# A change to a kernel

A Trainium2 kernel in raw Bass. Each change is traced through the code before it is run; then its result is given, and at the end why.

## The inputs

From the reference program:

~~~python
D_MODEL = 1024
BATCH = 1
SEQ = 256
DEPTH = 2
HEAD_DIM = 64
N_MOBA_HEADS = D_MODEL // (2 * HEAD_DIM)
N_DSA_HEADS = D_MODEL // (2 * HEAD_DIM)
MOBA_WIDTH = N_MOBA_HEADS * HEAD_DIM
DSA_WIDTH = N_DSA_HEADS * HEAD_DIM
MIX_WIDTH = MOBA_WIDTH + DSA_WIDTH
ROPE_THETA = 500000.0
ROPE_DIM = HEAD_DIM // 4
MOBA_BLOCK = 256
MOBA_TOPK = 3
MOBA_Q_CHUNK = 32
N_IDX_HEADS = 8
IDX_DIM = 64
DSA_TOPK = 256
DSA_Q_CHUNK = 64
D_FF = 2816
CONV_WIDTH = 3
NORM_EPS = 1e-6
N_MOD = 6
PROJ_WIDTH = 3 * MOBA_WIDTH + 3 * DSA_WIDTH + N_IDX_HEADS * IDX_DIM + IDX_DIM + N_IDX_HEADS
D_MIX = D_MODEL
S5_WIDTH = D_MIX // 2
S5_GROUP_CH = 16
S5_GROUPS = S5_WIDTH // S5_GROUP_CH
S5_STATE = 64
S5_CHUNK = 128
GLA_WIDTH = D_MIX - S5_WIDTH
GLA_HEADS = 4
GLA_DK = GLA_WIDTH // 2
GLA_HEAD_K = GLA_DK // GLA_HEADS
GLA_HEAD_V = GLA_WIDTH // GLA_HEADS
GLA_GATE_RANK = 16
GLA_GATE_TAU = 16.0
GLA_CHUNK = 64
IN_COLS = S5_WIDTH + 2 * GLA_DK + 2 * GLA_WIDTH + GLA_GATE_RANK
N_EXPERTS = 8
def setup_inputs(seed=0):
    out = dict(first_inputs(seed))
    for name, value in second_inputs(seed + 1).items():
        if name != "x":
            out[name + "_2"] = value
    return out
def setup_inputs(seed=0):
    import zlib
    import numpy as np
    out = dict(_drawn_inputs(seed))
    spreads = {}
    factors = {'g_post_mix': 3.225,
     'g_pre_ffn': 2.961,
     'b_conv': 3.409,
     'g_post_ffn': 4.053,
     'mod_b_2': 3.206,
     's5_lam_re_2': 64.0,
     's5_lam_im_2': 33.832,
     's5_log_dt_2': 35.912,
     's5_b_re_2': 35.408,
     's5_b_im_2': 54.616,
     's5_c_re_2': 43.696,
     's5_c_im_2': 38.544,
     's5_b_glu_2': 64.0,
     'gla_b_alpha_2': 8.0,
     'gla_head_gain_2': 5.808,
     'ln_mix_b_2': 2.721,
     'moe_b_router_2': 5.621,
     'ln_ffn_b_2': 2.839}
    for name, (base, spread) in spreads.items():
        noise = np.random.default_rng([zlib.crc32(name.encode()), seed]).standard_normal(out[name].shape)
        drawn = base * np.exp(spread * noise) if base else spread * noise
        out[name] = jnp.asarray(drawn.astype(out[name].dtype))
    for name, factor in factors.items():
        out[name] = (out[name] * factor).astype(out[name].dtype)
    return out
~~~

## The kernel

This version passes the check below. Parts that the changes do not touch are left out, as marked.

~~~python
import math
import numpy as np
# ... lines 3 to 8 stand in the diff
AX = mybir.AxisListType
P = 128
D = 1024
S = 256
NT = S // P
KD = D // P
LAYERS = 4
NMOD = 6
# ... lines 17 to 22 left out
FF = (2816, 2816, 3584, 3584)
NE = 8
CW = 256
SLOTS = 7
REGION = 20224
# ... lines 28 to 33 stand in the diff
LEVELS = [64, 32, 16, 8, 4, 2, 1, 0]
GROUPS = FF[3] // CW
CAP = P
# ... lines 37 to 52 left out
    key = np.arange(S)
# ... lines 54 to 74 left out
class Signals:
    def __init__(self, sems, known):
        self.sems, self.known = sems, known
        self.count, self.at, self.owner = {}, {}, {}
    def of(self, engine):
        return Done(self, engine)
    def until(self, *event):
        return self.sems[event[0]], self.known[event]
    def within(self, r, back, *event):
        name = event[0]
        each = self.known["each", name]
        return self.sems[name], r * each + max(self.known[event] - back * each, 0)
class Done:
    def __init__(self, signals, engine):
        self.signals, self.engine, self.last = signals, engine, None
    def begin(self):
        self.before = dict(self.signals.count)
# ... lines 92 to 94 left out
    def __call__(self, *event):
# ... lines 96 to 98 left out
        s.at[event] = s.count[name]
        self.last = (s.sems[name], s.count[name])
        return s.sems[name], 1
    def prev(self):
        return self.last
    def dma(self, *event):
        s, name = self.signals, event[0]
        assert event not in s.at, event
# ... lines 107 to 112 stand in the diff
    if l + 1 >= LAYERS:
        return []
    n, chunks = ffn_groups(l), NMOD * D // CW
    return list(range(chunks * g // n, chunks * (g + 1) // n))
def chunk_plan():
    plan = [(("ada", 0, q), ("mod_sum", 0, q)) for q in range(8)]
    for l in range(LAYERS):
# ... lines 120 to 129 left out
        for n in range(4):
            plan.append((("out", l, n), ("pe_used", "out", l, n)))
        for e in range(1):
            groups = ffn_groups(l)
            if l == 3:
# ... lines 135 to 141 stand in the diff
                    plan.append((("down", l, e, g - 1), ("pe_used", "down", l, e, g - 1)))
            plan.append((("down", l, e, groups - 1), ("pe_used", "down", l, e, groups - 1)))
    for e in ("first", "loop"):
        for g in range(GROUPS):
            for m in (0, 1):
                plan.append((("up", 3, e, g, m), ("moe_tile", "up", g, e)))
            if g:
                plan.append((("down", 3, e, g - 1), ("moe_used", "down", g - 1, e)))
        plan.append((("down", 3, e, GROUPS - 1), ("moe_used", "down", GROUPS - 1, e)))
    return plan
def program(nc, A, out, sems, known):
# ... lines 153 to 170 stand in the diff
    cos = sb("cos_sb", NT * 8).rearrange("p (t f) -> p t f", t=NT)
    sin = sb("sin_sb", NT * 8).rearrange("p (t f) -> p t f", t=NT)
    levels = sb("levels_sb", len(LEVELS) * P, U8).rearrange("p (n i) -> p n i", n=len(LEVELS))
# ... lines 174 to 180 stand in the diff
    c_act = sb("c_act", 2 * KD).rearrange("p (b k) -> p b k", b=2)
    s5p = sb("s5p", 2 * 5 * 16).rearrange("p (l v j) -> p l v j", l=2, v=5)
    s5t = sb("s5t", 12 * 16).rearrange("p (v j) -> p v j", v=12)
    stat = sb("stat", 64)
    minus_half = sb("minus_half", 4)
    w_alpha = sb("w_alpha", S)
    router = sb("router", KD * NE).rearrange("p (k e) -> p k e", k=KD)
# ... lines 188 to 194 stand in the diff
        def __call__(self, pattern, **sizes):
            n = math.prod(sizes.values())
            v = region[:, self.at:self.at + n]
            self.at += n
            assert self.at <= REGION, self.at
            names = " ".join(sizes)
            return v.rearrange(f"p ({names}) -> p {names}", **dict(list(sizes.items())[:-1])) if len(sizes) > 1 else v
# ... lines 202 to 220 left out
    eC = c2("", j=16, s=S)
    eS = c2("", j=16, s=S)
# ... lines 223 to 229 left out
    work_at = c2.at
    w5 = c2("", r=2, j=2, s=S)
    t5 = c2("", r=2, j=2, s=S)
    g5 = c2("", b=2, r=2, j=2, s=S)
# ... lines 234 to 244 stand in the diff
    gQ = cg("", b=2, n=512)
    gK = cg("", b=2, n=512)
# ... lines 247 to 265 left out
    psum = [nc.alloc_psum_tensor(f"bank{i}", [P, 512], F32)[:, :] for i in range(8)]
    bank_of = {}
# ... lines 268 to 271 left out
    def loaded(key, r=None):
        i = where[key]
        n = 16 * (i // SLOTS + 1)
        return sems[f"slot_loaded{i % SLOTS}"], n if r is None else r * (16 * 3 * GROUPS // SLOTS) + n
    def col(l, name, n=1, at=0):
        r = (PROW if l < 2 else PROW2)[name] + at
        b = 2 * l + r // P if l < 2 else 4 + l - 2
        return pcol[:, b, r % P:r % P + n]
    kinds = {"mod_w": "w_ada", "in": "w_in", "out": "w_out"}
    def source(key, turn=None):
        kind, l = key[0], key[1]
        li = l % 2
        if kind in ("ada", "in"):
            name = {("ada", 0): "w_ada", ("ada", 1): "mod_w_2", ("in", 0): "w_in", ("in", 1): "w_in_2"}[kind, l // 2]
            w = A[name][li]
            n = min(CW, w.shape[1] - key[2] * CW)
            return w[:, key[2] * CW:key[2] * CW + n].rearrange("(k p) n -> p k n", p=P), KD, n
        if kind == "glu":
            return A["s5_w_glu_2"][li].rearrange("(k p) n -> p k n", p=P), 4, 512
        if kind == "out":
            w = A["w_out" if l < 2 else "w_out_2"][li]
            return w[key[2] * 256:(key[2] + 1) * 256, :].rearrange("(k p) n -> p k n", p=P), 2, D
        e, g = key[2], key[3]
        if kind == "up":
            if l < 2:
                w = A[("w_up_act", "w_up_lin")[key[4]]][li]
            elif l == 2:
                w = A[("ffn_w_gate_2", "ffn_w_up_2")[key[4]]][0]
            else:
                w = A[("moe_w_gate_2", "moe_w_up_2")[key[4]]][0]
                w = w[0] if turn is None else w[bass.ds(turn, 1)].rearrange("e k n -> (e k) n")
            return w[:, g * CW:(g + 1) * CW].rearrange("(k p) n -> p k n", p=P), KD, CW
        w = A["w_down"][li] if l < 2 else A["ffn_w_down_2"][0] if l == 2 else A["moe_w_down_2"][0]
        if l == 3:
            w = w[0] if turn is None else w[bass.ds(turn, 1)].rearrange("e k n -> (e k) n")
        return w[g * CW:(g + 1) * CW, :].rearrange("(k p) n -> p k n", p=P), 2, D
# ... lines 308 to 313 stand in the diff
        return ("x_new", l - 1, "ffn") if l else ("x_loaded",)
    with nc.Block() as block:
        @block.tensor
        def _(pe):
# ... lines 318 to 320 left out
            def bank(key, freed, among=range(8)):
                b = among[turn[0] % len(among)]
                turn[0] += 1
                if user[b]:
                    pe.wait_ge(*until(*user[b]))
                user[b] = freed
                bank_of[key] = b
                return psum[b]
            def transposes(key, freed, pieces, among=range(8)):
# ... lines 330 to 332 left out
                m.then_inc(*done("pe_tile", *key))
            def mod_tile(l, q, among=range(8)):
                pe.wait_ge(*until("mod_sum", l, q))
                o = bank(("mod", l, q), ("mod_out", l, q), among)
                if q // 4 in (2, 5):
                    m = nc.tensor.matmul(o[:, 0:CW], ones, mod_acc[:, q % 4, :], start=True, stop=True)
                else:
                    for i in range(2):
                        m = nc.tensor.matmul(o[:, i:i + 1], mod_acc[:, q % 4, i * P:(i + 1) * P], ones[:, 0:1],
                                             start=True, stop=True)
                m.then_inc(*done("pe_tile", "mod", l, q))
# ... lines 344 to 352 left out
            def hT_ready(l, stage):
                pe.wait_ge(*until("hT", l, stage, 2))
                pe.wait_ge(*until("hTd", l, stage, 3))
# ... lines 356 to 365 left out
                m.then_inc(*done("pe_tile", *key))
# ... lines 367 to 377 left out
                m.then_inc(*done("pe_tile", *key))
# ... lines 379 to 398 left out
                        m.then_inc(*done("pe_tile", "idx", l, t, n))
            def attention(l):
                o = {}
                for u in range(len(UNITS1) + 2):
# ... lines 403 to 417 left out
                        m.then_inc(*done("pe_tile", "sc", l, u))
# ... lines 419 to 423 left out
                    if u >= 2:
# ... lines 425 to 434 left out
                        for i, h in enumerate(heads):
                            for kb in range(t + 1):
                                at = (i * (t + 1) + kb) * P
# ... lines 438 to 440 left out
                        m.then_inc(*done("pe_tile", "pv", l, u - 2))
# ... lines 442 to 447 left out
            def out_projection(l):
                tiles = [bank(("y", l, "mix", i), ("post", l, "mix", i), range(4, 8)) for i in range(4)]
                for n in range(4):
                    key = ("out", l, n)
                    pe.wait_ge(*loaded(key))
                    w = chunk(key)
                    for k in range(2):
                        kk = 2 * n + k
                        for i in range(4):
                            t, c = i // 2, i % 2
                            m = nc.tensor.matmul(tiles[i], hT[:, kk, t * P:(t + 1) * P], w[:, k, c * 512:(c + 1) * 512],
                                                 start=kk == 0, stop=kk == KD - 1, skip_group_check=True)
                    m.then_inc(*done("pe_used", *key))
# ... lines 461 to 492 stand in the diff
                    if user[b]:
                        pe.wait_ge(*until(*user[b]))
# ... lines 495 to 512 stand in the diff
                for n in (8, 0, 1, 2, 3):
# ... lines 514 to 525 left out
                m.then_inc(*done("pe_tile", "lg", l))
                def s5_in(u):
                    qq, i = u // 4, u % 4
                    for r in range(2):
# ... lines 530 to 534 left out
                        m.then_inc(*done("pe_tile", "bu", l, u, r))
# ... lines 536 to 553 left out
                    m.then_inc(*done("pe_tile", "s5o", l, u))
# ... lines 555 to 569 left out
                        m.then_inc(*done("pe_tile", *key))
# ... lines 571 to 583 left out
                    m.then_inc(*done("pe_tile", "glu", l, b))
# ... lines 585 to 591 left out
                    m.then_inc(*done("pe_tile", "off", l, par))
# ... lines 593 to 604 left out
                        m.then_inc(*done("pe_tile", "lv", l, n, par))
# ... lines 606 to 615 left out
                    m.then_inc(*done("pe_tile", "go", l, t))
# ... lines 617 to 645 left out
                    def up(g):
                        if g >= 2:
                            pe.wait_ge(*now("moe_vec", "h", g - 2))
                        elif r is not None:
                            pe.wait_ge(*within(r, 1, "moe_vec", "h", GROUPS - 2 + g, e))
                        if g == 0:
                            pe.wait_ge(*(until("moe_act", "xg", "start") if r is None else within(r, 1, "moe_act", "xg", e)))
                        o = up_b[g % 2]
                        for m in (0, 1):
                            key = ("up", 3, e, g, m)
                            pe.wait_ge(*loaded(key, r))
                            w = chunk(key)
                            for i in range(2):
                                at = (2 * m + i) * CAP
                                for k in range(KD):
                                    last = nc.tensor.matmul(o[:, at:at + CAP], w[:, k, i * P:(i + 1) * P], xg[:, k, :],
                                                            start=k == 0, stop=k == KD - 1)
                        last.then_inc(*done("moe_tile", "up", g, e))
                    def down(g):
                        key = ("down", 3, e, g)
                        pe.wait_ge(*loaded(key, r))
                        pe.wait_ge(*now("moe_vec", "h", g))
                        w = chunk(key)
                        for i in range(2):
                            for c in range(2):
                                last = nc.tensor.matmul(y_b[c], moe_h[:, g % 2, i, :], w[:, i, c * 512:(c + 1) * 512],
                                                        start=g + i == 0, stop=g == GROUPS - 1 and i == 1, skip_group_check=True)
                        last.then_inc(*done("moe_used", "down", g, e))
# ... lines 674 to 697 left out
                m.then_inc(*done("pe_tile", "places"))
# ... lines 699 to 719 left out
                    norm_tiles(l, "mix")
# ... lines 721 to 739 left out
                norm_tiles(l, "ffn")
# ... lines 741 to 751 left out
                    m.then_inc(*done("pe_tile", "router"))
# ... lines 753 to 756 left out
        def _(sp):
            body = where["up", 3, "loop", 0, 0]
            for i, (key, _) in enumerate(plan[:body]):
                if i >= SLOTS:
                    sp.wait_ge(*until(*plan[i - SLOTS][1]))
                src, _, _ = source(key)
                sp.dma_start(chunk(key), src).then_inc(sems[f"slot_loaded{i % SLOTS}"], 16)
            sp.wait_ge(*until("turns"))
            n = sp.value_load(turns[0:1, 0:1], min_val=NE - 1, max_val=TURNS - 1)
            with sp.Fori(0, n) as r:
                turn = sp.value_load(turns[0:1, bass.ds(r + 1, 1)], min_val=0, max_val=NE - 1)
                for c in range(3 * GROUPS):
                    key = plan[body + c][0]
                    src, _, _ = source(key, turn)
                    sp.wait_ge(*(within(r, 0, *plan[body + c - SLOTS][1]) if c >= SLOTS
                                 else within(r, 1, *plan[body + c - SLOTS + 3 * GROUPS][1])))
                    sp.dma_start(chunk(key), src).then_inc(sems[f"slot_loaded{(body + c) % SLOTS}"], 16)
            for i in range(4):
                t, c = i // 2, i % 2
                if c == 0:
                    sp.wait_ge(*until("x_new_t", LAYERS - 1, "ffn", t) if t == 0 else until("x_new", LAYERS - 1, "ffn"))
# ... lines 778 to 780 left out
        def _(pool):
            done = sig_pool
# ... lines 783 to 813 stand in the diff
                g, h = g5[:, u % 2], h5[:, u % 2]
                pool.wait_ge(*until("s5_g", l, u))
                if u >= 2:
                    pool.wait_ge(*until("pe_tile", "s5o", l, u - 2))
                nc.gpsimd.tensor_tensor(h[:, 0], c, g[:, 0], ALU.mult).then_inc(*done("pool_chain", l, "r", u, 0))
                nc.gpsimd.tensor_tensor(p5[:, 0], s, g[:, 1], ALU.mult).then_inc(*done("pool_chain", l, "r", u, 1))
                nc.gpsimd.tensor_tensor(h[:, 1], s, g[:, 0], ALU.mult).then_inc(*done("pool_chain", l, "r", u, 2))
                nc.gpsimd.tensor_tensor(p5[:, 1], c, g[:, 1], ALU.mult).then_inc(*done("pool_chain", l, "r", u, 3))
                pool.wait_ge(*done.prev())
                nc.gpsimd.tensor_tensor(h[:, 0], h[:, 0], p5[:, 0], ALU.subtract).then_inc(*done("pool_chain", l, "r", u, 4))
                nc.gpsimd.tensor_tensor(h[:, 1], h[:, 1], p5[:, 1], ALU.add).then_inc(*done("s5_h", l, u))
                pool.wait_ge(*done.prev())
# ... lines 826 to 828 left out
            for l in range(LAYERS):
# ... lines 830 to 834 left out
                else:
# ... lines 836 to 840 left out
                    nc.gpsimd.memset(gK, 0.0).then_inc(*done("gla_zero", l, 2))
                    for t in range(NT):
# ... lines 843 to 853 stand in the diff
                    for t in range(NT):
                        power(stat[:, 58:59], l, "post", "ffn", t)
        @block.scalar
        def _(act):
            done = sig_act
            def tile(*key):
                act.wait_ge(*until("pe_tile", *key))
                return psum[bank_of[key]]
            def run(out_, in_, func, *event, **kw):
                return nc.scalar.activation(out_, in_, func, **kw).then_inc(*done(*event))
            def load(dst, src, *event):
                return act.dma_start(dst, src).then_inc(*done.dma(*event))
            def squares(l, stage):
                for t in range(NT):
                    if t == 0:
                        act.wait_ge(*until(*x_ready(l, stage)))
                    else:
                        act.wait_ge(*done.prev())
                    run(junk, x[:, t, :], ACT.Square, "ssq", l, stage, t, accum_out=stat[:, 2 * (stage == "ffn") + t:2 * (stage == "ffn") + t + 1])
            def norm_out(l, stage):
                act.wait_ge(*until("scales", l, stage))
                b0 = 24 * (stage == "ffn")
                for b in (0, 2):
                    p_ = tile("norm", l, stage, b)
                    for i in range(2):
                        k = 2 * b + i
                        name = ("hT", l, stage, b) if i else ("hT_half", l, stage, b)
                        run(hT[:, k, :], p_[:, i * S:(i + 1) * S], ACT.Identity, *name,
                            scale=scale_col[:, int(stage == "ffn"), k:k + 1], bias=mod_col[:, l % 2, b0 + k:b0 + k + 1])
# ... lines 883 to 890 left out
                    act.wait_ge(*until("pe_used", "out", l, 3) if stage == "mix" else until("pe_used", "down", l, 0, ffn_groups(l) - 1))
                    run(junk[:, 0:512], psum[bank_of["y", l, stage, i]], ACT.Square, "y_ssq", l, stage, i,
                        accum_out=stat[:, 8 + i:9 + i])
            def mixer_one(l):
# ... lines 895 to 913 left out
                for b, name in ((1, "mq"), (2, "mk")):
                    for j in range(2):
                        p_ = tile("qk", l, b, name, j)
                        run(qk[:, b, 2 * j:2 * j + 2, :].rearrange("p c s -> p (c s)"), p_, ACT.Copy, "qk_out", l, name, j,
                            scale=0.125 if b == 1 else 1.0)
                for u, (g, t, n) in enumerate(UNITS1):
                    if g == 1 and (t, n) == (0, 0):
                        for b, name in ((0, "dq"), (3, "dk")):
                            for j in range(2):
                                p_ = tile("qk", l, b, name, j)
                                run(qk[:, b, 2 * j:2 * j + 2, :].rearrange("p c s -> p (c s)"), p_, ACT.Copy, "qk_out", l, name, j,
                                    scale=0.125 if b == 0 else 1.0)
                    act.wait_ge(*until("att_max", l, u))
                    if u >= 2:
                        act.wait_ge(*until("pe_tile", "pT", l, u - 2))
# ... lines 929 to 1006 left out
            def mixture():
                def picked(e, r):
                    for b in range(2):
                        act.wait_ge(*(until("moe_tile", "pick", b, e) if r is None else within(r, 0, "moe_tile", "pick", b, e)))
                        for i in range(4):
                            k = 4 * b + i
                            run(xg[:, k, :], psum[2 + b][:, i * CAP:(i + 1) * CAP], ACT.Identity,
                                *(("moe_act", "xg", e) if k == KD - 1 else ("moe_act", "xg", k, e)),
                                scale=scale_col[:, 1, k:k + 1], bias=mod_col[:, 1, 24 + k:25 + k])
                def body(e, r):
                    now = (lambda *ev: until(*ev, e)) if r is None else (lambda *ev: within(r, 0, *ev, e))
                    for g in range(GROUPS):
                        act.wait_ge(*now("moe_tile", "up", g))
# ... lines 1020 to 1028 left out
                    act.wait_ge(*now("moe_used", "down", GROUPS - 1))
# ... lines 1030 to 1034 left out
                n = act.value_load(turns[0:1, 0:1], min_val=NE - 1, max_val=TURNS - 1)
                done.begin()
# ... lines 1037 to 1042 stand in the diff
                act.dma_start(t_, A["const_" + name]).then_inc(*done.dma("const_dma", name))
            act.dma_start(x, A["x"][0].rearrange("(t p) d -> p t d", p=P)).then_inc(*done.dma("x_loaded"))
            n_rows = 0
            act.wait_ge(*until("prow_zero"))
            act.dma_start(crow[0:KD, :], A["c"][0].rearrange("(k p) -> k p", p=P)).then_inc(*done.dma("c_rows", 0))
            act.dma_start(crow[32:32 + KD, :], A["c_2"][0].rearrange("(k p) -> k p", p=P)).then_inc(*done.dma("c_rows", 1))
            for l in range(LAYERS):
                for name, r in (PROW if l < 2 else PROW2).items():
# ... lines 1051 to 1061 left out
                    at = 0
                    while at < n:
# ... lines 1064 to 1067 left out
                        act.dma_start(dst, src[at:at + take]).then_inc(*done.dma("param_dma", l, name, at))
# ... lines 1069 to 1092 left out
            for l in range(LAYERS):
# ... lines 1094 to 1104 left out
                if 1 <= l < 3:
                    act.wait_ge(*until("post", l, "mix", 3))
# ... lines 1107 to 1118 left out
                if l == 3:
                    load(earlier, A["const_earlier"], "const_moe", 0)
                    load(iota, A["const_iota"], "const_moe", 1)
                    act.wait_ge(*until("moe_shift"))
# ... lines 1123 to 1139 stand in the diff
        def _(dve):
            done = sig_dve
            v = nc.vector
            def tile(*key):
                dve.wait_ge(*until("pe_tile", *key))
                return psum[bank_of[key]]
            def after():
                dve.wait_ge(*done.prev())
            chain = [0]
            def link():
                chain[0] += 1
                return done("dve_chain", chain[0])
            def mod_sum(l, q):
                key = ("ada", l, q)
                dve.wait_ge(*loaded(key))
                if q >= 4:
                    dve.wait_ge(*until("pe_tile", "mod", l, q - 4))
                w, acc, ca = chunk(key), mod_acc[:, q % 4, :], c_act[:, l // 2, :]
                v.tensor_scalar(acc, w[:, 0, :], ca[:, 0:1], None, ALU.mult).then_inc(*link())
                for k in range(1, KD):
                    after()
                    v.scalar_tensor_tensor(acc, w[:, k, :], ca[:, k:k + 1], acc, ALU.mult, ALU.add)\
                        .then_inc(*(done("mod_sum", l, q) if k == KD - 1 else link()))
            def mod_out(l, q):
                p_ = tile("mod", l, q)
                m, c = q // 4, q % 4
                if m in (2, 5):
                    dve.wait_ge(*until(f"gate_bias_{'mix' if m == 2 else 'ffn'}{l}"))
                    dst = mod_gate[:, 0 if m == 2 else 1 + l % 2, c * CW:(c + 1) * CW]
                    v.tensor_tensor(dst, p_[:, 0:CW], dst, ALU.add).then_inc(*done("mod_out", l, q))
                else:
                    at = 8 * m + 2 * c
                    v.tensor_tensor(mod_col[:, l % 2, at:at + 2], p_[:, 0:2], col(l, "b_ada" if l < 2 else "mod_b_2", 2, at),
                                    ALU.add).then_inc(*done("mod_out", l, q))
# ... lines 1174 to 1199 left out
                        v.tensor_scalar(hT[:, k, :], p_[:, i * S:(i + 1) * S], scale_col[:, int(stage == "ffn"), k:k + 1],
                                        mod_col[:, l % 2, b0 + k:b0 + k + 1], ALU.mult, ALU.add)\
                            .then_inc(*(done("hTd", l, stage, b) if i else link()))
            def rope(l, c0, heads, *event):
                a = proj[:, :, c0:c0 + heads * HD].rearrange("p t (h d) -> p t h d", d=HD)
                x1, x2 = a[:, :, :, 0:8], a[:, :, :, 8:16]
                for t in range(NT):
# ... lines 1207 to 1209 left out
                    ta, tb, tc, td = (rope_t[:, i, t, 0:heads, :] for i in range(4))
# ... lines 1211 to 1269 left out
                            dve.wait_ge(*until("pe_tile", "pv", l, u - 3))
# ... lines 1271 to 1274 left out
                            dve.wait_ge(*until("pe_tile", "pv", l, u - 2))
# ... lines 1276 to 1290 left out
                y_done = ("pe_used", "out", l, 3) if stage == "mix" else ("pe_used", "down", l, 0, ffn_groups(l) - 1)
# ... lines 1292 to 1315 left out
                    v.scalar_tensor_tensor(xn[:, t, sl], gate[:, sl], 1.0, y, ALU.add, ALU.mult).then_inc(*done("post", l, stage, i))
# ... lines 1317 to 1332 left out
            def mixture():
                sel, cb = moe[:, 8], moe[:, 9]
# ... lines 1335 to 1370 left out
                def picks(e, at):
                    for t in range(NT):
                        v.tensor_scalar(pick[:, t, :], iota, place[:, t, at], None, ALU.is_equal).then_inc(*done("moe_vec", "p", t, e))
                        v.tensor_scalar(pick_w[:, t, :], iota, place[:, t, at], weight[:, t, at], ALU.is_equal, ALU.mult)\
                            .then_inc(*(done("moe_vec", "pick", e) if t else done("moe_vec", "w", t, e)))
                def add_z(name, e, i, *wait):
# ... lines 1377 to 1379 left out
                    v.tensor_tensor(o, psum[6 + i % 2], o, ALU.add).then_inc(*done(name, "z", i, *e))
# ... lines 1381 to 1397 left out
                    body("loop", r)
                done.end("moe_vec")
# ... lines 1400 to 1430 stand in the diff
                X, Y, TH, SH, T, U, FR, FI, M = (s5t[:, i, :] for i in (2, 3, 4, 5, 6, 7, 8, 9, 10))
                R, CO, SI, fr, fi = (s5p[:, l - 2, i, :] for i in range(5))
                def ts(o, i, a, b, f, g=None):
# ... lines 1434 to 1487 left out
                v.tensor_tensor(fi, fi, M, ALU.mult).then_inc(*(done("s5_params") if l == 3 else link()))
# ... lines 1489 to 1539 left out
                    dve.wait_ge(*until("pe_tile", "s5o", l, 4 * qq + 3))
# ... lines 1541 to 1572 left out
                        dve.wait_ge(*until("pe_tile", "off", l, 1) if m == 2 else until("pe_tile", "lv", l, m - 3, 1))
# ... lines 1574 to 1720 left out
    for last in (False, True):
# ... lines 1722 to 1732 left out
~~~

## The check

Each version is built for the chip and then run in the instruction-level simulator with its race detector on. The run must end, and the outputs must be finite and agree with the reference within bounds. A version can fail by a data race, a semaphore race, a deadlock, NaN or inf, wrong values, a read of memory that it has not written, or a refusal by the build. The simulator fills memory that was never written with NaN and refuses most reads of bytes that still belong to an earlier tile. The race detector takes semaphore waits and drains, with what follows from them, as order. Queue order serves between TensorE's matmuls and transposes, except in the row-tile case below; on another engine it does not order a compute instruction's write after an earlier compute instruction's read, whatever the distance. It also counts as data races, when nothing orders them, two engines on one PSUM bank and 32-partition quadrant, reads included; two matmuls from different row tiles of one tiling mode into one bank and quadrant; and two Pool instructions in which different Q7 cores both read or both write the same 16 partitions, the cores being counted from each operand's start partition. A wait on an engine's compute instruction covers its earlier compute instructions. Most reads of SBUF or PSUM bytes last written under another tensor's name are refused, padding included.

## Change 1, to the kernel above

~~~diff
--- before.py
+++ after.py
@@ -3,6 +3,7 @@
 import concourse.bass as bass
 from concourse import mybir
 F32 = mybir.dt.float32
+F32R = mybir.dt.float32r
 U8 = mybir.dt.uint8
 ALU = mybir.AluOpType
 ACT = mybir.ActivationFunctionType
@@ -28,6 +29,7 @@
 SLOT = KD * CW
 NEG = -1e30
 LOWEST = -3e38
+TSPAN = 32
 QI, KI, WI = 3072, 3584, 3648
 ALPHA = float(np.float32((2.0 * 2) ** 0.25))
 PROJ_ORDER = [12, 13, 14, 0, 1, 2, 3, 6, 7, 8, 9, 4, 5, 10, 11]
@@ -107,6 +109,17 @@
         s.count[name] = s.count.get(name, 0) + 16
         s.at[event] = s.count[name]
         return s.sems[name], 16
+def ffn_chunks(l):
+    chunks, n = [], ffn_groups(l)
+    for g in range(n + 1):
+        chunks += [("up", l, 0, g, m) for m in (0, 1) if g < n]
+        chunks += [("down", l, 0, g - 1)] if g else []
+    return chunks
+def chunk_used(key):
+    kind, l, _, g = key[:4]
+    if kind == "down":
+        return ("pe_used", "down", l, 0, g)
+    return ("pe_tile", "up", l, 0, 2 * g + 1) if key[4] else ("pe_used", "up", l, g)
 def ffn_groups(l):
     return FF[l] // CW
 def ada_in_ffn(l, g):
@@ -135,7 +148,7 @@
                 break
             for g in range(groups):
                 for m in (0, 1):
-                    plan.append((("up", l, e, g, m), ("pe_tile", "up", l, e, 2 * g + 1)))
+                    plan.append((("up", l, e, g, m), chunk_used(("up", l, e, g, m))))
                 for q in ada_in_ffn(l, g):
                     plan.append((("ada", l + 1, q), ("mod_sum", l + 1, q)))
                 if g:
@@ -153,18 +166,25 @@
     sig = Signals(sems, known)
     until, within = sig.until, sig.within
     sb = lambda name, cols, dt=F32: nc.alloc_sbuf_tensor(name, [P, cols], dt)[:, :]
+    parts = {}
+    def sb_split(name, cols):
+        t = sb(name, cols)
+        parts[name] = nc.alloc_sbuf_tensor_at(name + "_part", [P, cols], F32R, offset=nc.sbuf_base - 4 * cols)
+        return t
+    def split(ap):
+        return bass.AP(parts[ap.tensor.name], ap.offset, ap.ap)
     plan = chunk_plan()
     where = {key: i for i, (key, _) in enumerate(plan)}
     x = sb("x", NT * D).rearrange("p (t d) -> p t d", t=NT)
-    xn = sb("xn", NT * D).rearrange("p (t d) -> p t d", t=NT)
-    hT = sb("hT", KD * S).rearrange("p (k s) -> p k s", k=KD)
-    ring = sb("ring", SLOTS * SLOT)
+    xn = sb_split("xn", NT * D).rearrange("p (t d) -> p t d", t=NT)
+    hT = sb_split("hT", KD * S).rearrange("p (k s) -> p k s", k=KD)
+    ring = sb_split("ring", SLOTS * SLOT)
     mod_gate = sb("mod_gate", 3 * D).rearrange("p (m d) -> p m d", m=3)
     mod_col = sb("mod_col", 2 * 48).rearrange("p (b c) -> p b c", b=2)
     scale_col = sb("scale_col", 2 * KD).rearrange("p (b c) -> p b c", b=2)
     mod_acc = sb("mod_acc", 4 * CW).rearrange("p (b c) -> p b c", b=4)
     rows = sb("rows", 2 * D).rearrange("p (m d) -> p m d", m=2)
-    hf = sb("hf", 4 * S).rearrange("p (b s) -> p b s", b=4)
+    hf = sb_split("hf", 4 * S).rearrange("p (b s) -> p b s", b=4)
     ffn_tmp = sb("ffn_tmp", 4 * S).rearrange("p (b s) -> p b s", b=4)
     ident = sb("ident_sb", P)
     causal = sb("causal_sb", NT * S).rearrange("p (t s) -> p t s", t=NT)
@@ -174,7 +194,7 @@
     parity = sb("parity_sb", P)
     before = sb("before_sb", NE * NE).rearrange("p (a b) -> p a b", a=NE)
     ones = sb("ones", P)
-    prow = sb("prow", 6 * P).rearrange("p (n c) -> p n c", n=6)
+    prow = sb_split("prow", 6 * P).rearrange("p (n c) -> p n c", n=6)
     pcol = sb("pcol", 6 * P).rearrange("p (n c) -> p n c", n=6)
     crow = sb("crow", P)
     dt_row = sb("dt_row", 4).rearrange("p (l g) -> p l g", l=2)
@@ -188,7 +208,7 @@
     router_b = sb("router_b", NE)
     moe = sb("moe", 12 * NE * NT).rearrange("p (v t e) -> p v t e", v=12, t=NT)
     moe_pair = sb("moe_pair", 2 * NE * NE).rearrange("p (v a b) -> p v a b", v=2, a=NE)
-    region = sb("region", REGION)
+    region = sb_split("region", REGION)
     class Carve:
         def __init__(self, at=0):
             self.at = at
@@ -234,11 +254,16 @@
     h5 = c2("", b=2, r=2, j=2, s=S)
     p5 = c2("", r=2, j=2, s=S)
     cw = Carve(work_at)
-    e_tmp = cw("", r=2, j=16, s=64)
+    e_tmp = cw("", r=2, j=16, s=TSPAN)
     Bnat = cw("", r=2, j=16, c=32)
     Cnat = cw("", r=2, c=4, n=P)
     Cmask = cw("", r=2, c=4, n=P)
     assert cw.at <= c2.at
+    low, high = Carve(8192), Carve(work_at + 3 * 1024)
+    w_hi = [low("", n=SLOT), low("", n=SLOT), high("", n=SLOT), high("", n=SLOT)]
+    hf_hi = [prow.rearrange("p n c -> p (n c)")[:, i * S:(i + 1) * S] for i in range(2)] + [low("", s=S), low("", s=S)]
+    assert low.at <= work_at and high.at <= REGION
+    hT_hi = xn.rearrange("p t d -> p (t d)").rearrange("p (k s) -> p k s", k=KD)
     cg = Carve(work_at)
     gz = cg("", v=3, c=2, s=S)
     gD = cg("", b=2, n=512)
@@ -308,6 +333,10 @@
     def chunk(key):
         _, k, n = source(key)
         return slot(key)[:, 0:k * n].rearrange("p (k n) -> p k n", k=k)
+    def hi_part(key):
+        _, k, n = source(key)
+        i = ffn_chunks(key[1]).index(key)
+        return w_hi[i % len(w_hi)].rearrange("p (k n) -> p k n", k=k)
     def x_ready(l, stage):
         if stage == "ffn":
             return ("x_new", l, "mix")
@@ -461,32 +490,39 @@
             def ffn(l):
                 tiles = [None] * 4
                 up_banks = range(4)
-                def up(e, f):
-                    g, i = f // 2, f % 2
-                    o = bank(("up", l, e, f), ("up_out", l, e, f), up_banks)
+                def product(o, a_hi, a_lo, b_hi, b_lo, start, stop):
+                    nc.tensor.matmul(o, split(a_hi), split(b_hi), start=start, stop=False, skip_group_check=True)
+                    nc.tensor.matmul(o, split(a_lo), split(b_hi), start=False, stop=False, skip_group_check=True)
+                    return nc.tensor.matmul(o, split(a_hi), split(b_lo), start=False, stop=stop, skip_group_check=True)
+                def up(g):
+                    o = [bank(("up", l, 0, 2 * g + i), ("up_out", l, 0, 2 * g + i), up_banks) for i in range(2)]
                     for m in (0, 1):
-                        key = ("up", l, e, g, m)
-                        pe.wait_ge(*loaded(key))
-                        w = chunk(key)
-                        for k in range(KD):
-                            last = nc.tensor.matmul(o[:, m * S:(m + 1) * S], w[:, k, i * P:(i + 1) * P], hT[:, k, :],
-                                                    start=k == 0, stop=k == KD - 1)
-                    last.then_inc(*done("pe_tile", "up", l, e, f))
-                def down(e, f):
-                    g, i = f // 2, f % 2
-                    key = ("down", l, e, g)
-                    pe.wait_ge(*loaded(key))
-                    pe.wait_ge(*until("up_out", l, e, f))
-                    w = chunk(key)
-                    first, final = e == 0 and f == 0, e == experts - 1 and f == FF[l] // P - 1
-                    for j in range(4):
-                        t, c = j // 2, j % 2
-                        last = nc.tensor.matmul(tiles[j], hf[:, f % 4, t * P:(t + 1) * P], w[:, i, c * 512:(c + 1) * 512],
-                                                start=first, stop=final, skip_group_check=True)
-                    if i == 1:
-                        last.then_inc(*done("pe_used", *key))
-                experts = 1
-                hT_ready(l, "ffn")
+                        key = ("up", l, 0, g, m)
+                        pe.wait_ge(*until("w_lo", *key))
+                        w, wh = chunk(key), hi_part(key)
+                        for i in range(2):
+                            for k in range(KD):
+                                sl = slice(i * P, (i + 1) * P)
+                                last = product(o[i][:, m * S:(m + 1) * S], wh[:, k, sl], w[:, k, sl], hT_hi[:, k, :], hT[:, k, :],
+                                               k == 0, k == KD - 1)
+                            if m == 1:
+                                last.then_inc(*done("pe_tile", "up", l, 0, 2 * g + i))
+                            elif i == 1:
+                                last.then_inc(*done("pe_used", "up", l, g))
+                def down(g):
+                    key = ("down", l, 0, g)
+                    pe.wait_ge(*until("w_lo_down", l, g))
+                    w, wh = chunk(key), hi_part(key)
+                    for i in range(2):
+                        f = 2 * g + i
+                        pe.wait_ge(*until("up_out", l, 0, f))
+                        for j in range(4):
+                            t, c = j // 2, j % 2
+                            ts, cs = slice(t * P, (t + 1) * P), slice(c * 512, (c + 1) * 512)
+                            last = product(tiles[j], hf_hi[f % 4][:, ts], hf[:, f % 4, ts], wh[:, i, cs], w[:, i, cs],
+                                           f == 0, f == FF[l] // P - 1)
+                    last.then_inc(*done("pe_used", "down", l, 0, g))
+                pe.wait_ge(*until("hT_lo", l, 1))
                 turn[0] = 0
                 for j in range(4):
                     b = 4 + j
@@ -495,18 +531,15 @@
                     user[b] = ("post", l, "ffn", j)
                     bank_of["y", l, "ffn", j] = b
                     tiles[j] = psum[b]
-                fs = [(e, f) for e in range(experts) for f in range(FF[l] // P)]
-                lag = 2
-                for n in range(len(fs) + lag):
-                    if n < len(fs):
-                        up(*fs[n])
-                        if fs[n][1] % 2 == 1 and fs[n][1] > 1:
-                            for q in ada_in_ffn(l, fs[n][1] // 2 - 1):
-                                mod_tile(l + 1, q, up_banks)
-                    if n >= lag:
-                        down(*fs[n - lag])
-                for q in ada_in_ffn(l, ffn_groups(l) - 1):
-                    mod_tile(l + 1, q, up_banks)
+                groups = ffn_groups(l)
+                for g in range(groups + 1):
+                    if g:
+                        for q in ada_in_ffn(l, g - 1):
+                            mod_tile(l + 1, q, up_banks)
+                    if g < groups:
+                        up(g)
+                    if g:
+                        down(g - 1)
             def mixer_two(l):
                 norm_tiles(l, "mix")
                 hT_ready(l, "mix")
@@ -783,31 +816,43 @@
             nc.gpsimd.memset(minus_half, -0.5).then_inc(*done("pool_chain", "half"))
             nc.gpsimd.memset(ones, 1.0).then_inc(*done("memset_ones"))
             pool.wait_ge(*done.prev())
-            def tables(l):
-                sl = l - 2
-                eC4, eS4 = eC, eS
-                nc.gpsimd.tensor_copy(eC4[:, :, 0:1], s5p[:, sl, 1, :].unsqueeze(2)).then_inc(*done("pool_chain", l, "c0"))
-                nc.gpsimd.tensor_copy(eS4[:, :, 0:1], s5p[:, sl, 2, :].unsqueeze(2)).then_inc(*done("pool_chain", l, "s0"))
-                k = 1
-                while k < S:
-                    for h0 in range(0, k, 64):
-                        w = min(64, k)
-                        ca, sa = eC4[:, :, h0:h0 + w], eS4[:, :, h0:h0 + w]
-                        cb = eC4[:, :, k - 1:k].broadcast_to([P, 16, w])
-                        sb_ = eS4[:, :, k - 1:k].broadcast_to([P, 16, w])
-                        oc, os_ = eC4[:, :, k + h0:k + h0 + w], eS4[:, :, k + h0:k + h0 + w]
-                        ta, tb = e_tmp[:, 0, :, 0:w], e_tmp[:, 1, :, 0:w]
-                        pool.wait_ge(*done.prev())
-                        nc.gpsimd.tensor_tensor(oc, ca, cb, ALU.mult).then_inc(*done("pool_chain", l, k, h0, 0))
-                        nc.gpsimd.tensor_tensor(ta, sa, sb_, ALU.mult).then_inc(*done("pool_chain", l, k, h0, 1))
-                        nc.gpsimd.tensor_tensor(os_, sa, cb, ALU.mult).then_inc(*done("pool_chain", l, k, h0, 2))
-                        nc.gpsimd.tensor_tensor(tb, ca, sb_, ALU.mult).then_inc(*done("pool_chain", l, k, h0, 3))
-                        pool.wait_ge(*done.prev())
-                        nc.gpsimd.tensor_tensor(oc, oc, ta, ALU.subtract).then_inc(*done("pool_chain", l, k, h0, 4))
-                        nc.gpsimd.tensor_tensor(os_, os_, tb, ALU.add).then_inc(*done("pool_chain", l, k, h0, 5))
-                    k *= 2
+            def table_start(l):
+                nc.gpsimd.tensor_copy(eC[:, :, 0:1], s5p[:, l - 2, 1, :].unsqueeze(2)).then_inc(*done("pool_chain", l, "c0"))
+                nc.gpsimd.tensor_copy(eS[:, :, 0:1], s5p[:, l - 2, 2, :].unsqueeze(2)).then_inc(*done("pool_chain", l, "s0"))
+            def table_step(l, k, h0):
+                w = min(TSPAN, k)
+                ca, sa = eC[:, :, h0:h0 + w], eS[:, :, h0:h0 + w]
+                cb = eC[:, :, k - 1:k].broadcast_to([P, 16, w])
+                sb_ = eS[:, :, k - 1:k].broadcast_to([P, 16, w])
+                oc, os_ = eC[:, :, k + h0:k + h0 + w], eS[:, :, k + h0:k + h0 + w]
+                ta, tb = e_tmp[:, 0, :, 0:w], e_tmp[:, 1, :, 0:w]
                 pool.wait_ge(*done.prev())
-                nc.gpsimd.memset(stat[:, 63:64], 0.0).then_inc(*done("tables", l))
+                nc.gpsimd.tensor_tensor(oc, ca, cb, ALU.mult).then_inc(*done("pool_chain", l, k, h0, 0))
+                nc.gpsimd.tensor_tensor(ta, sa, sb_, ALU.mult).then_inc(*done("pool_chain", l, k, h0, 1))
+                nc.gpsimd.tensor_tensor(os_, sa, cb, ALU.mult).then_inc(*done("pool_chain", l, k, h0, 2))
+                nc.gpsimd.tensor_tensor(tb, ca, sb_, ALU.mult).then_inc(*done("pool_chain", l, k, h0, 3))
+                pool.wait_ge(*done.prev())
+                nc.gpsimd.tensor_tensor(oc, oc, ta, ALU.subtract).then_inc(*done("pool_chain", l, k, h0, 4))
+                nc.gpsimd.tensor_tensor(os_, os_, tb, ALU.add).then_inc(*done("pool_chain", l, k, h0, 5))
+            TABLE_STEPS = [(1 << i, h0) for i in range(8) for h0 in range(0, 1 << i, TSPAN)]
+            def ffn(l):
+                if l:
+                    pool.wait_ge(*until("post", l, "mix", 3))
+                    if l == 1:
+                        pool.wait_ge(*until("s5_params"))
+                    table_start(l + 1)
+                steps = list(TABLE_STEPS) if l else []
+                for g in range(ffn_groups(l)):
+                    key = ("down", l, 0, g)
+                    pool.wait_ge(*until("w_hi", *key))
+                    nc.gpsimd.tensor_tensor(split(chunk(key)), chunk(key), hi_part(key), ALU.subtract).then_inc(*done("w_lo_down", l, g))
+                    for k, h0 in steps[:4 if g == 0 else 1]:
+                        table_step(l + 1, k, h0)
+                    steps = steps[4 if g == 0 else 1:]
+                if l:
+                    assert not steps
+                    pool.wait_ge(*done.prev())
+                    nc.gpsimd.memset(stat[:, 63:64], 0.0).then_inc(*done("tables", l + 1))
             def rotate(l, u):
                 qq, i = u // 4, u % 4
                 c, s = eC[:, 8 * qq + i:8 * qq + i + 5:4, :], eS[:, 8 * qq + i:8 * qq + i + 5:4, :]
@@ -843,11 +888,8 @@
                         power(stat[:, 36:40], l, "gla", t)
                     for t in range(NT):
                         power(stat[:, 58:59], l, "post", "mix", t)
-                if l in (1, 2):
-                    pool.wait_ge(*until("post", l, "mix", 3))
-                    if l == 1:
-                        pool.wait_ge(*until("s5_params"))
-                    tables(l + 1)
+                if l < 3:
+                    ffn(l)
                 if l < 2:
                     power(stat[:, 42:44], l, "post", "ffn")
                 else:
@@ -1037,6 +1079,43 @@
                 with act.Fori(0, n) as r:
                     body("loop", r)
                 done.end("moe_act")
+            def ffn(l):
+                chunks = ffn_chunks(l)
+                def leading(key):
+                    i = chunks.index(key)
+                    act.wait_ge(*loaded(key))
+                    if i >= len(w_hi):
+                        act.wait_ge(*until(*chunk_used(chunks[i - len(w_hi)])))
+                    run(split(hi_part(key)), chunk(key), ACT.Copy, "w_hi", *key)
+                act.wait_ge(*until("hTd", l, "ffn", 3))
+                act.wait_ge(*done.prev())
+                for i in range(2):
+                    run(split(hT_hi[:, 4 * i:4 * i + 4, :]), hT[:, 4 * i:4 * i + 4, :], ACT.Copy, "hT_hi", l, i)
+                for m in (0, 1):
+                    leading(("up", l, 0, 0, m))
+                groups = ffn_groups(l)
+                for g in range(groups):
+                    if g + 1 < groups:
+                        for m in (0, 1):
+                            leading(("up", l, 0, g + 1, m))
+                    fs = (2 * g, 2 * g + 1)
+                    if l < 2:
+                        for f in fs:
+                            if g:
+                                act.wait_ge(*until("up_act", l, 0, f - 2))
+                            p_ = tile("up", l, 0, f)
+                            run(ffn_tmp[:, f % 2, :], p_[:, 0:S], ACT.Identity, "tap", l, f,
+                                scale=col(l, "w_conv", 1, 44 + f), bias=col(l, "b_conv", 1, f))
+                    for f in fs:
+                        if g:
+                            act.wait_ge(*until("up_out", l, 0, f - 2))
+                        if l < 2:
+                            act.wait_ge(*until("conv", l, f))
+                            run(ffn_tmp[:, 2 + f % 2, :], ffn_tmp[:, f % 2, :], ACT.Gelu_apprx_tanh, "up_act", l, 0, f)
+                        else:
+                            p_ = tile("up", l, 0, f)
+                            run(ffn_tmp[:, 2 + f % 2, :], p_[:, 0:S], ACT.Silu, "up_act", l, 0, f)
+                    leading(("down", l, 0, g))
             for name, t_ in (("ident", ident), ("parity", parity), ("causal", causal.rearrange("p t s -> p (t s)")),
                              ("rope_cos", cos.rearrange("p t f -> p (t f)")), ("rope_sin", sin.rearrange("p t f -> p (t f)")),
                              ("levels", xn[:, 0, :]), ("before", before.rearrange("p a b -> p (a b)"))):
@@ -1123,17 +1202,7 @@
                     run(moe[:, 7], moe[:, 6], ACT.Exp, "moe_exp")
                     mixture()
                     continue
-                for e in range(1):
-                    for f in range(FF[l] // P):
-                        n = e * (FF[l] // P) + f
-                        if n >= 2:
-                            act.wait_ge(*until("up_out", l, *divmod(n - 2, FF[l] // P)))
-                        if l < 2:
-                            act.wait_ge(*until("conv", l, f))
-                            run(ffn_tmp[:, 2 + n % 2, :], ffn_tmp[:, n % 2, :], ACT.Gelu_apprx_tanh, "up_act", l, e, f)
-                        else:
-                            p_ = tile("up", l, e, f)
-                            run(ffn_tmp[:, 2 + n % 2, :], p_[:, 0:S], ACT.Silu, "up_act", l, e, f)
+                ffn(l)
                 if l < 2:
                     post_squares(l, "ffn")
         @block.vector
@@ -1400,31 +1469,52 @@
                 for i in range(4):
                     add_z("moe_last", (), i, *until("moe_tail", "z", i, "tail"))
             def ffn(l):
-                pending = []
-                for e in range(1):
-                    for f in range(FF[l] // P):
-                        n = e * (FF[l] // P) + f
-                        p_ = tile("up", l, e, f)
-                        if l < 2:
-                            a, u = ffn_tmp[:, n % 2, :], p_[:, 0:S]
-                            w = [col(l, "w_conv", 1, 22 * i + f) for i in range(3)]
-                            if n >= 2:
-                                dve.wait_ge(*until("up_act", l, e, f - 2))
-                            v.tensor_scalar(a, u, w[2], col(l, "b_conv", 1, f), ALU.mult, ALU.add).then_inc(*link())
-                            after()
-                            v.scalar_tensor_tensor(a[:, 1:S], u[:, 0:S - 1], w[1], a[:, 1:S], ALU.mult, ALU.add).then_inc(*link())
-                            after()
-                            v.scalar_tensor_tensor(a[:, 2:S], u[:, 0:S - 2], w[0], a[:, 2:S], ALU.mult, ALU.add).then_inc(*done("conv", l, f))
-                        dve.wait_ge(*until("up_act", l, e, f))
-                        g = ffn_tmp[:, 2 + n % 2, :]
-                        v.tensor_tensor(hf[:, f % 4, :], g, p_[:, S:2 * S], ALU.mult).then_inc(*done("up_out", l, e, f))
-                        if f % 2 == 1:
-                            for q in ada_in_ffn(l, f // 2):
-                                mod_sum(l + 1, q)
-                                if pending:
-                                    mod_out(l + 1, pending.pop(0))
-                                pending.append(q)
-                for q in pending:
+                def rest(key):
+                    dve.wait_ge(*until("w_hi", *key))
+                    v.tensor_tensor(split(chunk(key)), chunk(key), hi_part(key), ALU.subtract).then_inc(*done("w_lo", *key))
+                for i in range(2):
+                    dve.wait_ge(*until("hT_hi", l, i))
+                    h = hT[:, 4 * i:4 * i + 4, :]
+                    v.tensor_tensor(split(h), h, hT_hi[:, 4 * i:4 * i + 4, :], ALU.subtract).then_inc(*done("hT_lo", l, i))
+                for m in (0, 1):
+                    rest(("up", l, 0, 0, m))
+                groups = ffn_groups(l)
+                for g in range(groups):
+                    qs = ada_in_ffn(l, g)
+                    for q in qs[0:1]:
+                        mod_sum(l + 1, q)
+                    if g + 1 < groups:
+                        rest(("up", l, 0, g + 1, 0))
+                    if g:
+                        for q in ada_in_ffn(l, g - 1):
+                            mod_out(l + 1, q)
+                    for q in qs[1:]:
+                        mod_sum(l + 1, q)
+                    if g + 1 < groups:
+                        rest(("up", l, 0, g + 1, 1))
+                    fs = (2 * g, 2 * g + 1)
+                    if l < 2:
+                        for back in (1, 2):
+                            for f in fs:
+                                a, u = ffn_tmp[:, f % 2, :], psum[bank_of["up", l, 0, f]][:, 0:S]
+                                if back == 1:
+                                    dve.wait_ge(*until("tap", l, f))
+                                elif f == fs[0]:
+                                    after()
+                                v.scalar_tensor_tensor(a[:, back:S], u[:, 0:S - back], col(l, "w_conv", 1, 22 * (2 - back) + f),
+                                                       a[:, back:S], ALU.mult, ALU.add)\
+                                    .then_inc(*(done("conv", l, f) if back == 2 else link()))
+                    for f in fs:
+                        p_ = tile("up", l, 0, f)
+                        dve.wait_ge(*until("up_act", l, 0, f))
+                        v.tensor_tensor(hf[:, f % 4, :], ffn_tmp[:, 2 + f % 2, :], p_[:, S:2 * S], ALU.mult).then_inc(*link())
+                    after()
+                    for f in fs:
+                        v.tensor_copy(split(hf_hi[f % 4]), hf[:, f % 4, :]).then_inc(*link())
+                    after()
+                    for f in fs:
+                        v.tensor_tensor(split(hf[:, f % 4, :]), hf[:, f % 4, :], hf_hi[f % 4], ALU.subtract).then_inc(*done("up_out", l, 0, f))
+                for q in ada_in_ffn(l, groups - 1):
                     mod_out(l + 1, q)
             def s5_params(l):
                 dt, lre, lim = s5t[:, l - 2, :], col(l, "s5_lam_re_2", 16), col(l, "s5_lam_im_2", 16)
~~~

### Trace

1. The hunks in order.
 - `F32R` and `TSPAN = 32` are added.
 - `ffn_chunks` and `chunk_used` list the layer's chunks and their release events; the plan uses the latter for up chunks.
 - `sb_split` allocates a tensor and, with `alloc_sbuf_tensor_at(name + "_part", ...)`, a second F32R tensor over the same bytes. It is applied to xn, hT, ring, hf, prow and region.
 - `e_tmp` shrinks. `w_hi` (four slots), `hf_hi` (prow and region) and `hT_hi` (xn) are laid over old space, and `hi_part` picks a slot.
 - PE `ffn` is rewritten as three F32R products per term, with per-group order and new waits.
 - Pool gets `table_start`, `table_step` and an `ffn` that subtracts the down weights between table steps.
 - ACT gets `ffn` with `leading`, the hT split and the conv tap.
 - DVE gets `rest`, the hT remainder, the hf split and a rearranged conv.

2. SBUF space. The `_part` tensors start at `nc.sbuf_base - 4 * cols`, which is the start of the tensor just allocated if the base grows upward. No cols are added, and `e_tmp` goes from 2·16·64 = 2048 to 2·16·32 = 1024 words. `low` takes 8192 + 2·2048 + 2·256 = 12800, asserted against `work_at`; `high` takes 4096 more from `work_at + 3072`, asserted against REGION = 20224. The line setting `work_at` is left out, but the old code put 10·1024 words of work after it, so the high carve fits whenever c2 did. No growth.

3. Operand legality. `split` keeps offset and pattern and swaps the handle; F32 and F32R are both four bytes, so element offsets carry over. Each matmul output is 256 or 512 fp32 columns within one bank. Both operands of every product go through `split`, so dtypes agree. ACT, DVE and Pool outputs are SBUF; Pool reads ring and region only, no PSUM. Nothing here breaks a stated rule.

4. PSUM groups. For g = 0, m = 0, `o[0]` columns 0..255 get 8·3 products, with start at k = 0 only on the first. Then `o[1]`, another bank, then m = 1 columns 256..511 with a new start. The Trainium skill's PSUM page says a start clears the bits of the whole bank but not the data; the m = 0 half is finished by then, so its sums stay. In `down`, `f == 0` alone starts each of the four banks, once per j. Sums are right.

5. Does `leading` overwrite a `w_hi` slot still in use? List order: up0m0 (0), up0m1 (1), up1m0 (2), up1m1 (3), down0 (4), up2m0 (5), up2m1 (6), down1 (7). Index 4 waits `("pe_used","up",l,0)`, fired after both i of m = 0. Index 5 waits `pe_tile up 1`, fired at m = 1, i = 1. Index 6 waits `pe_used up 1`. Index 8 (up3m0) reuses down0's slot and waits `pe_used down 0`. The last, down10 at l = 0 (index 32), waits for index 28, which is down9's predecessor set: up10m0 is 2+27 = 29, so 28 is down8. Each PE use waits on `w_lo`, which follows the DVE or Pool read. The slots are ordered.

6. Could the group order deadlock? PE: up(0), mod(0), up(1), down(0). With banks 0..3: up(0) takes 0, 1; two mod tiles take 2, 3; up(1) takes 0, 1 and waits `up_out` 0 and 1, which DVE gives at the end of group 0. Before that DVE needs `w_hi` of up1, whose ACT slots 2 and 3 are free. mod(1) wants banks 2, 3, so `mod_out` of group 0; DVE does those in group 1 after `rest(up2m0)`, needing index 5's `pe_tile up 1`, already past. `rest(up2m1)` needs index 6's `pe_used up 1`, which PE reaches in up(1) without DVE group 1. No cycle appears in these trips. A middle trip repeats with indices shifted by three. At the last trip g = 10 no `rest` remains and the tail `mod_out` loop follows PE's mods. The ring order is up, ada, down g-1.

7. conv and hf reuse. ACT's tap waits `up_act f - 2` on its own queue before rewriting `ffn_tmp[f % 2]`; its own PSUM read ends before DVE's `tap` wait, while the other f's tap is in another bank. `up_act` waits `up_out f - 2`, so `ffn_tmp[2 + f % 2]` is free. For back = 2, `after()` at the first f covers both earlier links. `hf[f % 4]` and `hf_hi[f % 4]` at f = 4 need down(0) finished. DVE's f = 4 waits `pe_tile up 4`, and PE issues up(2) after down(0) on its ordered queue. That closes it.

8. Are the table bytes apart from `w_hi`? eC and eS are each 16·256 = 4096 words; the lines where c2 starts are left out, but `Carve(8192)` fits tables at 0..8191. `e_tmp` ends at `work_at + 1024`, below `high`. TABLE_STEPS: k = 1..32 give six, 64 gives two, 128 gives four, so 12. Layers 1 and 2 have 11 groups: 4 + 10 = 14 ≥ 12, so `assert not steps` holds.

9. Who wrote each byte, under which name? PE reads `split(...)` everywhere: ring_part, hT_part, hf_part, each last written by `split` outputs. The low parts hold: DMA writes ring, ACT and DVE read ring, then DVE writes ring_part, which PE reads.

10. Do the high parts hold? ACT runs `run(split(hT_hi[:, 4 * i:4 * i + 4, :]), hT[...], ACT.Copy, "hT_hi", l, i)`. The destination handle is `parts["xn"]`, the tensor `xn_part`. DVE then waits `hT_hi` and issues `v.tensor_tensor(split(h), h, hT_hi[:, 4 * i:4 * i + 4, :], ALU.subtract)`. That third operand has no `split`, so it reads tensor `xn`. For l = 0, i = 0 these are bytes 0..4095 of each partition, last written under `xn_part`. The check refuses such a read. No write under `xn` stands between.

11. The same shape recurs. `rest` reads `hi_part(key)` as region after `split(hi_part(key))` wrote region_part; Pool does it for down. `hf_hi[f % 4]` is read as prow or region after a `_part` write. So the fault lies on every layer below 3 and does not depend on timing.

12. Remaining doubt: whether the simulator counts an explicit overlay as another tensor. The check's wording goes by name, and `name + "_part"` is a different one. Later unsplit reads of xn follow fresh writes by the norm and post code, much of it left out.

13. Forecast: ordering, slots, banks and table steps hold on the printed lines. The certain finding is the DVE read of `hT_hi` under `xn` after ACT wrote `xn_part`, met at layer 0's first split. The run should be refused there as a read of another tensor's data.

Verdict before the run: it reads memory that it has not written, or goes out of bounds (chance of passing: 23 in 100).

### Result

The version read memory that it had not written, or went out of bounds.

~~~text
RuntimeError: Attempt to read data for sbuf tensor xn (id: 7) accessed memory that's potentially conflicting with
  - xn_part_49 (line 172, 
~~~

## Trying a fix

Steps 10 and 11 found it: the message's `xn` is the handle of the unsplit `hT_hi` operand, and `xn_part` the one ACT wrote. It is cut at line 172. The repair reads all four high operands, `hf_hi` and both `hi_part` uses included, through `split`.

~~~diff
--- before.py
+++ after.py
@@ -846,5 +846,5 @@
                     key = ("down", l, 0, g)
                     pool.wait_ge(*until("w_hi", *key))
-                    nc.gpsimd.tensor_tensor(split(chunk(key)), chunk(key), hi_part(key), ALU.subtract).then_inc(*done("w_lo_down", l, g))
+                    nc.gpsimd.tensor_tensor(split(chunk(key)), chunk(key), split(hi_part(key)), ALU.subtract).then_inc(*done("w_lo_down", l, g))
                     for k, h0 in steps[:4 if g == 0 else 1]:
                         table_step(l + 1, k, h0)
@@ -1472,9 +1472,9 @@
                 def rest(key):
                     dve.wait_ge(*until("w_hi", *key))
-                    v.tensor_tensor(split(chunk(key)), chunk(key), hi_part(key), ALU.subtract).then_inc(*done("w_lo", *key))
+                    v.tensor_tensor(split(chunk(key)), chunk(key), split(hi_part(key)), ALU.subtract).then_inc(*done("w_lo", *key))
                 for i in range(2):
                     dve.wait_ge(*until("hT_hi", l, i))
                     h = hT[:, 4 * i:4 * i + 4, :]
-                    v.tensor_tensor(split(h), h, hT_hi[:, 4 * i:4 * i + 4, :], ALU.subtract).then_inc(*done("hT_lo", l, i))
+                    v.tensor_tensor(split(h), h, split(hT_hi[:, 4 * i:4 * i + 4, :]), ALU.subtract).then_inc(*done("hT_lo", l, i))
                 for m in (0, 1):
                     rest(("up", l, 0, 0, m))
@@ -1514,5 +1514,5 @@
                     after()
                     for f in fs:
-                        v.tensor_tensor(split(hf[:, f % 4, :]), hf[:, f % 4, :], hf_hi[f % 4], ALU.subtract).then_inc(*done("up_out", l, 0, f))
+                        v.tensor_tensor(split(hf[:, f % 4, :]), hf[:, f % 4, :], split(hf_hi[f % 4]), ALU.subtract).then_inc(*done("up_out", l, 0, f))
                 for q in ada_in_ffn(l, groups - 1):
                     mod_out(l + 1, q)
~~~

Each high part is now written and read under one `_part` name, while the original values are still read under the plain name that wrote them. No wait, count or byte of space changes. New is an F32R input beside an F32 one on DVE and Pool. A second fault may show: `high` starts at `work_at + 3 * 1024`, where `Cmask` lies, and the users of `Cmask` are left out. The odds still favour a pass. Chance of passing: 66 in 100.

The patched version passed the check.

The run confirms that the read names were the fault and that an F32R input beside an F32 one passes on DVE and Pool; the patched version was not run on a chip. The patch only quiets the check: it reads the same bytes after the same waits, typed F32R instead of F32, and nothing of the change is given up. The `Cmask` risk rested on left-out users, and no fault showed there. The four changed lines were run only together.

## Why change 1 failed

The check refuses most reads of bytes last written under another tensor's name. Before the change `xn`, `hT`, `ring`, `hf`, `prow` and `region` each had a single handle, and the views carved from them kept it. On a chip both names are the same bytes, and DVE's wait on `hT_hi` orders the read after ACT's write, so only the checker objects.

The trace in hindsight. Step 10 decided it, and step 11 found the other three reads that the patch also changes. Step 2 is false: "10·1024 words of work" is 7·1024 (`w5`, `t5`, `p5` 1024 each; `g5`, `h5` 2048 each), exactly where `high` ends, 3072 + 4096 = 7168, so `high` still fits whenever `c2` does. Its "The line setting `work_at` is left out" is false too: `work_at = c2.at` is printed, and only earlier lines that fix `c2.at` are left out. Step 3 is false: "Pool reads ring and region only", but `table_start` also reads `s5p`. Step 6's "A middle trip repeats" is false for the banks: group 5 of layer 0 has 13 - 10 = 3 mod tiles, not two, and group 0 of layer 2 has one, so the banks rotate; the patched version keeps the same order and did not deadlock. Step 8 is false: "Layers 1 and 2 have 11 groups"; layer 2 has 3584 / 256 = 14, so 4 + 13 = 17 steps fit, and the assertion still holds. Step 8's place for the tables rested on left-out lines. Step 9's "PE reads `split(...)` everywhere" holds for PE's `ffn` only: `out_projection` reads `hT` and `chunk(key)` unsplit. For a down chunk it is Pool, not DVE, that writes `ring_part`. The runs settle step 12's doubt: an overlay counts as another tensor.

To carry over. When a change lays a second named tensor over the same bytes, list for each operand the name under which those bytes were last written, and check that every later read, not only the matmul's, uses that name.
